# A change to a kernel

A Trainium2 kernel in raw Bass. Each change is traced through the code before it is run; then its result is given, and at the end why.

## The inputs

From the reference program:

~~~python
D_MODEL = 1024
BATCH = 1
SEQ = 512
DEPTH = 1
DN_ALPHA = (2.0 * DEPTH) ** 0.25
DN_BETA = (8.0 * DEPTH) ** -0.25
LN_EPS = 1e-5
NEG = -1e30
BIG = 1e6
POOL_WINDOWS = (2, 4, 8, 16)
POOL_GROUP = D_MODEL // 8
POOL_WIDTH = POOL_GROUP * len(POOL_WINDOWS)
NSA_HEAD_DIM = 64
NSA_HEADS = D_MODEL // 128
NSA_KV_HEADS = 2
NSA_HPG = NSA_HEADS // NSA_KV_HEADS
NSA_WIDTH = NSA_HEADS * NSA_HEAD_DIM
NSA_KV_WIDTH = 3 * 2 * NSA_KV_HEADS * NSA_HEAD_DIM
CMP_LEN = 32
CMP_STRIDE = 16
CMP_HIDDEN = 2 * NSA_HEAD_DIM
SLC_LEN = 64
SLC_TOPN = 8
WIN_LEN = 512
Q_BLOCK = 128
REL_BUCKETS = 32
REL_MAX_DIST = 128
SSD_D_INNER = D_MODEL
SSD_HEAD_DIM = 64
SSD_HEADS = SSD_D_INNER // SSD_HEAD_DIM
SSD_GROUPS = 4
SSD_HPG = SSD_HEADS // SSD_GROUPS
SSD_STATE = 128
SSD_CONV = 4
SSD_CHUNK = 128
SSD_XBC = SSD_D_INNER + 2 * SSD_GROUPS * SSD_STATE
SSD_IN_WIDTH = SSD_D_INNER + SSD_XBC + SSD_HEADS
N_EXPERTS = 16
N_EXPERT_GROUPS = 4
EXPERTS_PER_GROUP = N_EXPERTS // N_EXPERT_GROUPS
~~~

The reference program's inputs, by name, type and shape:

~~~text
x: float32 [1, 512, 1024]
ln0_g: float32 [1024]
ln0_b: float32 [1024]
w_in: float32 [1, 1024, 7976]
pool_w: float32 [1, 4, 128, 128]
pool_scale: float32 [1, 512]
cmp_k_pe: float32 [1, 32, 64]
cmp_k_w1: float32 [1, 2048, 128]
cmp_k_w2: float32 [1, 128, 64]
cmp_v_pe: float32 [1, 32, 64]
cmp_v_w1: float32 [1, 2048, 128]
cmp_v_w2: float32 [1, 128, 64]
rel_bias: float32 [32, 8]
conv_w: float32 [1, 4, 2048]
conv_b: float32 [1, 2048]
dt_bias: float32 [1, 16]
a_log: float32 [1, 16]
d_skip: float32 [1, 16]
ssd_norm_g: float32 [1, 1024]
w_br_pool: float32 [1, 512, 1024]
w_br_nsa: float32 [1, 512, 1024]
w_br_ssd: float32 [1, 1024, 1024]
w_out: float32 [1, 1024, 1024]
ln1_g: float32 [1, 1024]
ln1_b: float32 [1, 1024]
router_w: float32 [1024, 16]
router_b: float32 [16]
exp_w1: float32 [1, 16, 1024, 512]
exp_w3: float32 [1, 16, 1024, 512]
exp_w2: float32 [1, 16, 512, 1024]
ln2_g: float32 [1, 1024]
ln2_b: float32 [1, 1024]
~~~

## The kernel

This version passes the check below. Parts that the changes do not touch are left out, as marked.

~~~python
import math
from contextlib import ExitStack
import numpy as np
import concourse.bass as bass
from concourse import mybir
F32 = mybir.dt.float32
ALU = mybir.AluOpType
ACT = mybir.ActivationFunctionType
AX = mybir.AxisListType
P = 128
T = 512
D = 1024
TB = T // P
# ... lines 14 to 17 left out
HEADS, KVG, HPG, DH = 8, 2, 4, 64
BUCKETS = 32
MAX_DIST = 128
CMP_LEN, CMP_STRIDE = 32, 16
NCMP = (T - CMP_LEN) // CMP_STRIDE + 1
WINDOWS = (2, 4, 8, 16)
SG, SE, SP, SN = 4, 4, 64, 128
SH = SG * SE
NE, DE = 16, 512
FT = DE // P
SPARE = (2 * T - NE) // P
CM_PROJ = 28
# ... lines 30 to 33 left out
C_LN0G, C_LN0B, C_LN1G, C_LN1B, C_PS, C_CW, C_CB, C_NG, C_PEK, C_PEV, C_END = (
# ... lines 35 to 37 left out
R_DTB, R_ALOG, R_DSK, R_RB = 0, 16, 32, 48
def build_program(nc, x, w_cm, w_tm, w_vd, cols, rows, lnrows, fixed, onehot, table, pool_w, w1c_in, w2kv,
                  w_out, w_rt, e13, e2, out, bias_dram, xs_dram, ys_dram):
    with ExitStack() as ctx:
# ... lines 42 to 45 left out
        bank = [ctx.enter_context(nc.psum_tensor(f"bank{i}", [P, 512], F32)) for i in range(8)]
        r_mid = sb("r_mid", [P, 4096 + SLOTS * D + 4096])
        r_h, r_ring, r_qkv = (r_mid[:, a:b] for a, b in ((0, 4096), (4096, 9216), (9216, 13312)))
        r_big = sb("r_big", [P, 6 * 4096])
        r_tmp = sb("r_tmp", [P, 5632])
        r_late = sb("r_late", [P, 6144])
        r_o, r_oT, r_pool = (r_late[:, i * 2048:(i + 1) * 2048] for i in range(3))
        colv = sb("colv", [P, C_END])
        fix = sb("fix", [P, K_END])
        rowv = sb("rowv", [P, 4 * SH])
        small = sb("small", [P, 1280])
        vbd = sb("vbd", [P, KVG, HPG, DH])
        kcT = sb("kcT", [P, NCMP])
        def view(region, off, *dims):
            v = region[:, off:off + int(np.prod(dims))]
            names = "abcde"[:len(dims)]
            if len(dims) == 1:
                return v
            return v.rearrange(f"p ({' '.join(names)}) -> p {' '.join(names)}",
                               **{n: d for n, d in zip(names[1:], dims[1:])})
        hT = view(r_h, 0, KT, T)
        ring = view(r_ring, 0, SLOTS, KT, P)
        h1T = view(r_ring, 0, KT, T)
        zs = view(r_big, 0, TB, D)
        ytok = view(r_big, 4096, TB, D)
        xsT = view(r_big, 8192, 8, T)
        yT = view(r_big, 12288, 8, T)
        bcT = view(r_big, 16384, 8, T)
        strips = view(r_big, 20480, HEADS, T)
        btok = view(r_big, 20480, TB, SG, SN)
        xin = view(r_big, 0, TB, D)
        xnorm = view(r_big, 4096, TB, D)
        wz = [view(r_big, 12288, KT, 512), view(r_big, 4096, KT, 512)]
        wvd = view(r_big, 8192, KT, VD)
        w1c = view(r_big, 16384, 2, 16, P)
        wo = view(r_big, 16384, 2, KT, 512)
        qT = view(r_qkv, 0, 4, T)
        kT = [view(r_qkv, 2048, T), view(r_qkv, 2560, T)]
        vtok = view(r_qkv, 3072, TB, 2, KVG, DH)
        mT = view(r_qkv, 0, KT, T)
        tok2 = view(r_o, 0, 2, KVG, T)
        oacc = view(r_o, 0, TB, HEADS, DH)
        oT = view(r_oT, 0, 4, T)
        pcs = view(r_oT, 0, TB, HEADS, 32)
        pct = view(r_oT, 1024, 2, 2, P)
        poolT = view(r_pool, 0, 4, T)
        ident, tri, cap, aident, ones = (fix[:, k:k + P] for k in (K_ID, K_TRI, K_CAP, K_AID, K_ONE))
        rowok = fix[:, K_ROW:K_ROW + 1]
        eid = fix[:, K_EID:K_EID + NE]
        eoff = fix[:, K_EOFF:K_EOFF + NE]
        thr = fix[:, K_THR:K_THR + 3]
        spare_i = fix[:, K_SPI:K_SPI + SPARE]
        lower16 = fix[:, K_LOW16:K_LOW16 + NE * NE].rearrange("p (i j) -> p i j", i=NE)
        lower = fix[:, K_LOW:K_LOW + 16].rearrange("p (i j) -> p i j", i=4)
        invc = fix[:, K_INV:K_INV + 64].rearrange("p (g w) -> p g w", g=4)
        used = [0]
        def sm(*dims):
            n = int(np.prod(dims))
            used[0] += n
            assert used[0] <= 1280
            return view(small, used[0] - n, *dims)
        stats, mv, sdev, rstd = sm(TB, 2, 6), sm(TB, 2), sm(TB), sm(TB)
        dtx, dtm, dte, dt, dta = sm(TB, SH), sm(TB, SH), sm(TB, SH), sm(TB, SH), sm(TB, SH)
        acs, negacs, eacs, decin, cdec = sm(TB, SH), sm(TB, SH), sm(TB, SH), sm(TB, SH), sm(TB, SH)
        expa = sm(SH)
        ngate = sm(TB, 3, HEADS)
        nmax, psums = sm(2, TB, HEADS), sm(2, TB, HEADS)
        ogate = sm(3, TB, HEADS)
        cmax, csum = sm(TB, HEADS), sm(TB, HEADS)
        yss, yrt, yrs = sm(TB, SG), sm(TB, SG), sm(TB, SG)
        bvec = sm(2)
        slot_wt = sm(TB, 2)
        slot_no = sm(TB, 2).bitcast(mybir.dt.uint32)
        spare_info = sm(SPARE + 1).bitcast(mybir.dt.int32)
        onehot_sb, table_sb = r_tmp[0:BUCKETS + 1, 0:REVN], r_tmp[0:BUCKETS + 1, REVN:REVN + HEADS]
        bias_sb = r_tmp[0:HEADS, 700:700 + REVN]
        w2c = view(r_tmp, 1400, 2, DH)
        hidc = view(r_tmp, 1600, 2, KVG, NCMP)
        poolw = view(r_tmp, 1800, 4, P)
        praw = view(r_tmp, 2320, T + 16)
        pw = [view(r_tmp, 2320 + 528 * (i + 1), T + 16) for i in range(2)]
        pr = view(r_tmp, 3904, T)
# ... lines 128 to 130 left out
        osc = view(r_tmp, 4608, HEADS, DH)
        xdt = [view(r_tmp, 0, D), view(r_o, 0, D)]
        xdd = view(r_tmp, 1024, D)
        xsd = view(r_tmp, 2048, D)
# ... lines 135 to 140 left out
        n1 = view(r_tmp, 0, TB, D)
        wrt = view(r_pool, 0, KT, NE)
        lnr = view(r_late, 0, 2, D)
        ew13 = [view(r, o, 2, KT, DE) for r, o in ((r_big, 0), (r_big, 12288), (r_mid, 0))]
        ew2 = [view(r, o + 8192, FT, D) for r, o in ((r_big, 0), (r_big, 12288), (r_mid, 0))]
        xg = [view(r_late, i * D, D) for i in range(3)]
        xgT = view(r_late, 3 * D, KT, P)
        eout = view(r_late, 4 * D, D)
# ... lines 149 to 155 stand in the diff
        gt, ge = view(r_pool, 704, TB * 4, 4, 4), view(r_pool, 960, TB * 4, 4, 4)
        big16 = view(r_pool, 704, NE, NE)
        rank, gsc, grank, ing = (view(r_pool, 1216, TB * 4, 4), view(r_pool, 1280, TB, 4),
                                 view(r_pool, 1296, TB, 4), view(r_pool, 1312, TB, 4))
        lmax, lsum, wden = view(r_pool, 1328, TB), view(r_pool, 1332, TB), view(r_pool, 1336, TB)
        slot_a, slot_b = view(r_pool, 1340, TB), view(r_pool, 1344, TB)
        cnt, spn, spx = view(r_pool, 1348, NE), view(r_pool, 1364, NE), view(r_pool, 1380, NE)
        slotf, spf = view(r_pool, 1396, TB, 2), view(r_pool, 1404, SPARE + 1)
        thr_gt = view(r_pool, 1412, NE, 3)
        sp_le = view(r_pool, 1460, SPARE, NE)
        names = """ld_const ld_bias ld_cmp ld_vd ld_strip ld_poolw st_bias ld_wo ld_rt ld_ln st_out
            ln_stat ln_sd ln_rstd ln_norm ln_turned hT_act hT_dve
            proj_done act_freed dve_freed cmp_mm cmp_pe cmp_hid cmp2_mm cmp_kc cmp_vc bias_mm bias_rows zeroed
            vd_mm vd_used z_mm z_silu pool_in pool_out pool_mm pool_scaled conv_first conv_sum conv_done dv ac gp
            soft_abs soft_ln decay_a gates_e sc_mm sc_max p_done p_turned pt_copied o_mm o_read o_acc o_turned oT_copied
            cs_mm cs_sub cs_exp cs_turned cs_copied co_mm co_read gate_w
            acs_mm acs_neg acs_exp bt_turned bt_copied xt_turned xt_copied xdt_done xdd_done xsd_done
            seg_mm seg_cap seg_exp seg_done y_mm y_read st_mm st_new y_gated y_sq y_ms y_sd y_norm y_turned yT_done
            gate_mm gate_sig br_mm br_used m_add mT_done mix_mm mix_read rt_mm rt_max rt_exp comb_done
            zero_tile zeroed_x zeroed_y sel_done pos_mm slots_done ld_ln1 tok_dve tok_gp st_h x_turned xT_act xT_dve
            up_mm up_silu hid_done h_turned hidT_done dn_mm out_act out_dve st_y back_a ln2_out""".split()
        S = {n: sem(n) for n in names}
        ld_x = [sem(f"ld_x{i}") for i in range(TB)]
        ld_z = [sem(f"ld_z{i}") for i in range(2)]
        ld_ring = [sem(f"ld_ring{i}") for i in range(SLOTS)]
        ld_w13 = [sem(f"ld_w13_{i}") for i in range(3)]
# ... lines 182 to 188 stand in the diff
            if i < 12:
                return S["act_freed"], i - 1
            return S["conv_sum"], 3 * (i - 11)
        units = [(br, qb, h) for br in range(2) for qb in range(TB) for h in range(HEADS)]
        nvalid = [7 + 8 * qb for qb in range(TB)]
# ... lines 194 to 196 left out
        def _(sp):
# ... lines 198 to 200 left out
            sp.dma_start(colv[:, :], cols).then_inc(S["ld_const"], 16)
            sp.dma_start(rowv[:, :], rows.partition_broadcast(P)).then_inc(S["ld_const"], 16)
            def load_tile(i):
                if i >= SLOTS:
                    sp.wait_ge(S["proj_done"], i - SLOTS + 1)
# ... lines 206 to 209 left out
            sp.dma_start(w1c, w1c_in).then_inc(S["ld_cmp"], 16)
            sp.dma_start(w2c, w2kv).then_inc(S["ld_cmp"], 16)
            sp.dma_start(onehot_sb, onehot).then_inc(S["ld_bias"], 16)
            sp.dma_start(table_sb, table).then_inc(S["ld_bias"], 16)
            for i in range(4, 8):
                load_tile(i)
# ... lines 216 to 226 stand in the diff
            skewed = bass.AP(bias_dram.tensor, 0, [[P * (REVN + 1), HEADS], [REVN + 1, P], [1, REVN]])
# ... lines 228 to 238 stand in the diff
                sp.wait_ge(S["proj_done"], CM_PROJ)
                sp.dma_start(ring[:, s, :, :], w_cm[CM_PROJ + s].rearrange("p (k n) -> p k n", k=KT)
                             ).then_inc(ld_ring[s], 16)
            sp.wait_ge(S["y_mm"], 16)
            for half in range(2):
                sp.dma_start(wo[:, half], w_out[half]).then_inc(S["ld_wo"], 16)
            with sp.Fori(1, KT) as j:
                for s in range(BR_TILES):
# ... lines 247 to 250 left out
                    src = w_cm[bass.ds(CM_PROJ + s + j * BR_TILES, 1), :, :].rearrange("a p (k n) -> (a p) k n", k=KT)
# ... lines 252 to 258 left out
            def load_tokens(tile, buf):
                sp.dma_start(xg[buf], xs_dram[bass.ds(tile * P, P), :]).then_inc(ld_xg[buf], 16)
# ... lines 261 to 284 left out
            n_spare = sp.value_load(spare_info[0:1, SPARE:SPARE + 1], min_val=0, max_val=SPARE)
            with sp.Fori(0, SPARE) as i:
# ... lines 287 to 299 left out
        def _(pe):
            mm = nc.tensor.matmul
            tr = nc.tensor.transpose
            pe.wait_ge(S["ld_const"], 16 * NCONST)
# ... lines 304 to 308 left out
            def proj(i):
                pe.wait_ge(ld_ring[i % SLOTS], 16 * (i // SLOTS + 1))
                if i >= 2:
                    pe.wait_ge(*release(i - 2))
                for k in range(KT):
                    last = mm(bank[i % 2][:, :], ring[:, i % SLOTS, k, :], hT[:, k, :], start=(k == 0), stop=(k == KT - 1))
                last.then_inc(S["proj_done"], 1)
            pe.wait_ge(S["hT_act"], KT // 2)
            pe.wait_ge(S["hT_dve"], KT // 2)
            for i in range(8):
                proj(i)
            pe.wait_ge(S["ld_cmp"], 32)
            pe.wait_ge(S["dve_freed"], 2)
            for kv in range(2):
                for l in range(CMP_LEN // 2):
                    rhs = tok2[:, kv, :, 2 * l:2 * l + CMP_STRIDE * (NCMP - 1) + 1:CMP_STRIDE]
                    last = mm(bank[2 + kv][:, 0:KVG * NCMP].rearrange("p (g n) -> p g n", g=KVG), w1c[:, kv, l, :], rhs,
                              start=(l == 0), stop=(l == CMP_LEN // 2 - 1))
                for l in range(CMP_LEN // 2):
                    c = (C_PEK, C_PEV)[kv] + l
                    last = mm(bank[2 + kv][:, 64:65], w1c[:, kv, l, :], colv[:, c:c + 1],
                              start=(l == 0), stop=(l == CMP_LEN // 2 - 1))
                last.then_inc(S["cmp_mm"], 1)
            pe.wait_ge(S["ld_bias"], 32)
            for i in range(2):
                mm(bank[6 + i][0:HEADS, 0:REVN // 2], table_sb, onehot_sb[:, i * REVN // 2:(i + 1) * REVN // 2],
                   start=True, stop=True).then_inc(S["bias_mm"], 1)
            pe.wait_ge(S["cmp_hid"], 2)
            for g in range(KVG):
                mm(bank[4][g * DH:(g + 1) * DH, 0:NCMP], w2c[:, 0, :], hidc[:, 0, g, :], start=True, stop=True)
            for g in range(KVG):
                for h in range(HPG):
                    last = mm(bank[5][32 * h:32 * h + NCMP, g * DH:(g + 1) * DH], hidc[:, 1, g, :], w2c[:, 1, :],
                              start=True, stop=True)
            last.then_inc(S["cmp2_mm"], 1)
            pe.wait_ge(S["ld_vd"], 16)
            pe.wait_ge(S["cmp_kc"], 1)
            pe.wait_ge(S["cmp_vc"], HPG)
            for b in range(TB):
# ... lines 348 to 381 stand in the diff
                    pe.wait_ge(S["co_read"], qb)
                for g in range(KVG):
# ... lines 384 to 389 stand in the diff
                n = (qb + 1) * P
                if u >= 3:
                    pe.wait_ge(S["sc_max"], u - 2)
                mm(bank[u % 3][:, 0:n], qT[g * DH:(g + 1) * DH, i, qb * P:(qb + 1) * P], kT[br][g * DH:(g + 1) * DH, 0:n],
# ... lines 394 to 402 left out
            def values(u):
# ... lines 404 to 408 left out
                for kb in range(qb + 1):
                    last = mm(bank[5 + n % 2][:, h * DH:(h + 1) * DH], att_pt[u % 3][:, kb, :], vtok[:, kb, br, h // HPG, :],
                              start=(kb == 0), stop=(kb == qb))
                last.then_inc(S["o_mm"], 1)
            def turn_o(qb):
# ... lines 414 to 416 left out
                for ct in range(4):
                    last = tr(bank[7][:, ct * P:(ct + 1) * P], oacc[:, qb, 2 * ct:2 * ct + 2, :].rearrange("p h d -> p (h d)"), ident)
                last.then_inc(S["o_turned"], 1)
            def z_product(m):
                n, k = divmod(m, KT)
                half, b = divmod(n, TB)
                if k == 0:
                    if b == 0:
                        pe.wait_ge(ld_z[half], 16)
                    if n == 0:
                        pe.wait_ge(S["bias_rows"], 2)
                    else:
                        pe.wait_ge(S["z_silu"], n)
# ... lines 430 to 438 stand in the diff
                    scores(u)
                if 2 <= u < NU + 2:
                    turn(u - 2)
                if u >= 3:
# ... lines 443 to 456 left out
            for n in range(2 * TB):
                c, half = divmod(n, 2)
# ... lines 459 to 462 left out
                for i in range(4):
                    last = tr(bank[2 + n % 2][:, i * P:(i + 1) * P], xsT[:, half * 4 + i, c * P:(c + 1) * P], ident)
                last.then_inc(S["xt_turned"], 1)
            pe.wait_ge(S["decay_a"], 1)
            a_all = dta.rearrange("p c h -> p (c h)")
            mm(bank[4][:, 0:64], tri, a_all, start=True, stop=True)
            mm(bank[4][:, 64:128], ones, a_all, start=True, stop=True).then_inc(S["acs_mm"], 1)
            def seg(n):
# ... lines 471 to 474 left out
                for e in range(SE):
                    h = g * SE + e
                    mm(bank[n % 2][:, e * P:(e + 1) * P], dta[:, c, h:h + 1].to_broadcast([P, P]), tri, start=True, stop=True)
                mm(bank[2 + n % 2][:, 0:P], bcT[:, g, c * P:(c + 1) * P], bcT[:, 4 + g, c * P:(c + 1) * P],
                   start=True, stop=True).then_inc(S["seg_mm"], 1)
            def y_and_state(n):
# ... lines 481 to 494 left out
                if c < TB - 1:
# ... lines 496 to 498 left out
                    mm(stb[:, 0:256], btok[:, c, g, :], xdd[:, g * 256:(g + 1) * 256], start=True, stop=True).then_inc(S["st_mm"], 1)
# ... lines 500 to 638 left out
            n_spare = pe.value_load(spare_info[0:1, SPARE:SPARE + 1], min_val=0, max_val=SPARE)
            with pe.Fori(0, SPARE) as i:
# ... lines 641 to 646 left out
        def _(act):
            ac = nc.scalar.activation
            act.wait_ge(S["ln_stat"], 1)
            ac(sdev, mv[:, :, 1], ACT.Sqrt).then_inc(S["ln_sd"], 1)
            def turned_to(dst, base, g0, b0):
                for k in range(0, KT, 2):
                    act.wait_ge(S["ln_turned"], base + k + 1)
                    ac(dst[:, k, :], bank[k][:, :], ACT.Identity, scale=colv[:, g0 + k:g0 + k + 1],
                       bias=colv[:, b0 + k:b0 + k + 1]).then_inc(S["hT_act"], 1)
            act.wait_ge(S["ld_const"], 16 * NCONST)
            turned_to(hT, 0, C_LN0G, C_LN0B)
            for i in (2, 3):
                act.wait_ge(S["proj_done"], i + 1)
                ac(kT[i - 2], bank[i % 2][:, :], ACT.Copy).then_inc(S["act_freed"], 1)
            for i in range(4, 8):
                act.wait_ge(S["proj_done"], i + 1)
                ac(qT[:, i - 4, :], bank[i % 2][:, :], ACT.Copy, scale=DH ** -0.5).then_inc(S["act_freed"], 1)
            for kv in range(2):
                act.wait_ge(S["cmp_mm"], kv + 1)
                ac(bvec[:, kv:kv + 1], bank[2 + kv][:, 64:65], ACT.Copy).then_inc(S["cmp_pe"], 1)
            act.wait_ge(S["cmp_pe"], 2)
            for kv in range(2):
                ac(hidc[:, kv], bank[2 + kv][:, 0:KVG * NCMP].rearrange("p (g n) -> p g n", g=KVG), ACT.Gelu_apprx_tanh,
                   bias=bvec[:, kv:kv + 1]).then_inc(S["cmp_hid"], 1)
            act.wait_ge(S["cmp2_mm"], 1)
            ac(kcT[:, :], bank[4][:, 0:NCMP], ACT.Copy).then_inc(S["cmp_kc"], 1)
            for g in range(4):
                i = 8 + g
                act.wait_ge(S["proj_done"], i + 1)
                if g >= 1:
                    act.wait_ge(S["pool_out"], g)
                else:
                    act.wait_ge(S["zeroed"], 3)
                ac(praw[:, 16:], bank[i % 2][:, :], ACT.Copy).then_inc(S["act_freed"], 1)
            def conv_out(i):
# ... lines 682 to 689 stand in the diff
                    act.wait_ge(S["cmp_mm"], 2)
                act.wait_ge(S["proj_done"], 12 + i + 1)
                ac(dst, bank[i % 2][:, :], ACT.Identity, scale=colv[:, C_CW + 48 + i:C_CW + 49 + i],
                   bias=colv[:, C_CB + i:C_CB + i + 1]).then_inc(S["conv_first"], 1)
# ... lines 694 to 709 stand in the diff
                if u >= 3:
                    act.wait_ge(S["p_turned"], u - 2)
                ac(att_p[u % 3][:, 0:n], att_s[u % 3][:, 0:n], ACT.Exp, scale=-1.0, bias=nmax[:, br, qb, h:h + 1],
                   accum_out=psums[:, br, qb, h:h + 1]).then_inc(S["p_done"], 1)
                if u % KT == KT - 1:
# ... lines 715 to 720 stand in the diff
            for n in range(2 * TB):
                c, half = divmod(n, 2)
                act.wait_ge(S["xt_turned"], n + 1)
                ac(ytok[:, c, half * 512:(half + 1) * 512], bank[2 + n % 2][:, :], ACT.Copy).then_inc(S["xt_copied"], 1)
            act.wait_ge(S["acs_neg"], 3)
            for dst, src in ((eacs, acs), (decin, decin), (cdec, cdec)):
                ac(dst, src, ACT.Exp).then_inc(S["acs_exp"], 1)
            for n in range(16):
                act.wait_ge(S["seg_cap"], 4 * (n + 1))
                ac(segd[n % 2], segd[n % 2], ACT.Exp).then_inc(S["seg_exp"], 1)
            for c in range(TB):
                act.wait_ge(S["y_gated"], c + 1)
                for g in range(SG):
                    ac(r_qkv[:, 0:256], ytok[:, c, g * 256:(g + 1) * 256], ACT.Square, accum_out=yss[:, c, g:g + 1]).then_inc(S["y_sq"], 1)
                    act.wait_ge(S["y_sq"], c * SG + g + 1)
            act.wait_ge(S["y_ms"], 1)
            ac(yrt, yrt, ACT.Sqrt).then_inc(S["y_sd"], 1)
            for n in range(2 * TB):
                c, half = divmod(n, 2)
                act.wait_ge(S["y_turned"], n + 1)
                for i in range(4):
                    k = half * 4 + i
                    last = ac(yT[:, k, c * P:(c + 1) * P], bank[6 + n % 2][:, i * P:(i + 1) * P], ACT.Copy, scale=colv[:, C_NG + k:C_NG + k + 1])
                last.then_inc(S["yT_done"], 1)
            def sigmoids(j, first):
                for s in range(3):
# ... lines 747 to 749 left out
                    ac(gsb[s], bank[s][:, :], ACT.Sigmoid).then_inc(S["gate_sig"], 1)
# ... lines 751 to 754 left out
            for b in range(TB):
                act.wait_ge(S["mix_mm"], b + 1)
                for half in range(2):
                    last = ac(n1[:, b, half * 512:(half + 1) * 512], bank[(6, 0)[b % 2] + half][:, :], ACT.Copy)
                last.then_inc(S["mix_read"], 1)
            act.wait_ge(S["ln_stat"], 2)
            ac(sdev, mv[:, :, 1], ACT.Sqrt).then_inc(S["ln_sd"], 1)
            turned_to(h1T, KT, C_LN1G, C_LN1B)
            act.wait_ge(S["rt_max"], 1)
            ac(lg, lg, ACT.Exp).then_inc(S["rt_exp"], 1)
            def tokens_out(k, first=False):
# ... lines 766 to 768 left out
                ac(xgT[:, 0:4, :].rearrange("p k t -> p (k t)"), bank[2][:, :], ACT.Copy).then_inc(S["xT_act"], 1)
            def silu(k, first=False):
# ... lines 771 to 773 left out
                ac(upv, bank[0][:, :], ACT.Silu).then_inc(S["up_silu"], 1)
            def out_half(k, first=False):
# ... lines 776 to 778 left out
                ac(eout[:, 0:512], bank[5][:, :], ACT.Copy).then_inc(S["out_act"], 1)
# ... lines 780 to 794 left out
            n_spare = act.value_load(spare_info[0:1, SPARE:SPARE + 1], min_val=0, max_val=SPARE)
            with act.Fori(0, SPARE) as i:
# ... lines 797 to 801 left out
            ac(sdev, mv[:, :, 1], ACT.Sqrt).then_inc(S["ln_sd"], 1)
        @block.gpsimd
        def _(gp):
            g_ = nc.gpsimd
            g_.memset(praw[:, 0:16], 0.0).then_inc(S["zeroed"], 1)
# ... lines 807 to 813 stand in the diff
            gp.wait_ge(S["ld_const"], 16 * NCONST)
            for g, w in enumerate(WINDOWS):
                gp.wait_ge(S["act_freed"], 6 + g + 1)
                src, span, flip = praw, 1, 0
                while span < w:
                    dst = pw[flip]
                    g_.tensor_tensor(dst[:, 16:], src[:, 16:], src[:, 16 - span:16 - span + T], ALU.add).then_inc(S["gp"], 1)
# ... lines 821 to 823 left out
                g_.tensor_scalar(pr[:, 16:], src[:, 32:], 1.0 / w, None, ALU.mult).then_inc(S["gp"], 1)
                g_.tensor_tensor(pr[:, 0:16], src[:, 16:32], invc[:, g, :], ALU.mult).then_inc(S["gp"], 1)
                step += 2
                gp.wait_ge(S["gp"], step)
                g_.tensor_tensor(poolT[:, g, :], pr, praw[:, 16:], ALU.subtract).then_inc(S["pool_out"], 1)
                gp.wait_ge(S["pool_out"], g + 1)
            for c in range(TB):
                gp.wait_ge(S["xdt_done"], c + 1)
                if c < TB - 1:
                    if c >= 1:
                        gp.wait_ge(S["st_mm"], SG * c)
                    g_.tensor_tensor(xdd.rearrange("p (h d) -> p h d", h=SH), xdt[c % 2].rearrange("p (h d) -> p h d", h=SH),
                                     decin[:, c, :].unsqueeze(2).broadcast_to([P, SH, SP]), ALU.mult).then_inc(S["xdd_done"], 1)
                if c >= 1:
                    gp.wait_ge(S["y_gated"], c)
                g_.tensor_tensor(xsd.rearrange("p (h d) -> p h d", h=SH), ytok[:, c, :].rearrange("p (h d) -> p h d", h=SH),
                                 rowv[:, R_DSK:R_DSK + SH].unsqueeze(2).broadcast_to([P, SH, SP]), ALU.mult).then_inc(S["xsd_done"], 1)
            gp.wait_ge(S["ld_ln1"], 32)
            gp.wait_ge(S["ln_turned"], 2 * KT)
            for b in (2, 3):
                g_.tensor_tensor(n1[:, b, :], n1[:, b, :], lnr[:, 0, :], ALU.mult).then_inc(S["tok_gp"], 1)
                gp.wait_ge(S["tok_gp"], (b - 2) * 2 + 1)
                g_.tensor_tensor(n1[:, b, :], n1[:, b, :], lnr[:, 1, :], ALU.add).then_inc(S["tok_gp"], 1)
# ... lines 847 to 849 left out
            gp.wait_ge(S["zeroed_x"], 16 * (NE + SPARE))
# ... lines 851 to 854 left out
            def store(k):
                gp.wait_ge(S["out_act"], k + 1)
                gp.wait_ge(S["out_dve"], k + 1)
                g_.dma_start(ys_dram[bass.ds(k * P, P), :], eout).then_inc(S["st_y"], 16)
# ... lines 859 to 865 left out
            gp.wait_ge(S["zeroed_y"], 16 * SPARE)
            gp.sem_inc(S["back_a"], 1)
            for b in range(TB):
                for k in range(2):
                    g_.indirect_dma_start(by_token[:, b, k, :], None, ys_dram,
                                          bass.IndirectOffsetOnAxis(ap=slot_no[:, b, k:k + 1], axis=0)).then_inc(ld_back[b], 16)
        @block.vector
        def _(dve):
            v = nc.vector
            chain = [0]
            def then(ins):
                chain[0] += 1
                ins.then_inc(S["dv"], 1)
                dve.wait_ge(S["dv"], chain[0])
            def stats_of(b, halves):
                for i, half in enumerate(halves):
                    last = v.bn_stats(stats[:, b, i, :], half)
# ... lines 883 to 892 left out
            then(v.reciprocal(rstd, sdev))
            for b in range(TB):
                v.tensor_scalar(xnorm[:, b, :], xin[:, b, :], mv[:, b, 0:1], rstd[:, b:b + 1], ALU.subtract, ALU.mult).then_inc(S["ln_norm"], 1)
            def turned_to(dst, base, g0, b0):
                for k in range(1, KT, 2):
                    dve.wait_ge(S["ln_turned"], base + k + 1)
                    v.tensor_scalar(dst[:, k, :], bank[k][:, :], colv[:, g0 + k:g0 + k + 1], colv[:, b0 + k:b0 + k + 1],
                                    ALU.mult, ALU.add).then_inc(S["hT_dve"], 1)
            dve.wait_ge(S["ld_const"], 16 * NCONST)
            turned_to(hT, 0, C_LN0G, C_LN0B)
            for kv in range(2):
                dve.wait_ge(S["proj_done"], kv + 1)
                for g in range(KVG):
                    rows_g = bank[kv][g * DH:(g + 1) * DH, :]
                    v.tensor_copy(tok2[0:DH, kv, g, :], rows_g)
                    last = v.tensor_copy(tok2[DH:P, kv, g, 0:T - 1], rows_g[:, 1:T])
                last.then_inc(S["dve_freed"], 1)
            for i in range(2):
                dve.wait_ge(S["bias_mm"], i + 1)
                v.tensor_copy(bias_sb[:, i * REVN // 2:(i + 1) * REVN // 2], bank[6 + i][0:HEADS, 0:REVN // 2]).then_inc(S["bias_rows"], 1)
            dve.wait_ge(S["cmp2_mm"], 1)
            dve.wait_ge(S["zeroed"], 4)
            for h in range(HPG):
                rows_h = slice(32 * h, 32 * h + NCMP)
                v.tensor_copy(vbd[rows_h, :, h, :], bank[5][rows_h, 0:KVG * DH].rearrange("p (g d) -> p g d", g=KVG)).then_inc(S["cmp_vc"], 1)
            for b in range(TB):
                dve.wait_ge(S["vd_mm"], b + 1)
# ... lines 920 to 925 stand in the diff
                for n, back in enumerate((1, 2, 3)):
                    tap = C_CW + (3 - back) * 16 + i
                    if n:
# ... lines 929 to 973 stand in the diff
                    br, qb, h = units[u]
                    n = (qb + 1) * P
                    dve.wait_ge(S["sc_mm"], u + 1)
                    if u >= 3:
                        dve.wait_ge(S["p_done"], u - 2)
                    v.tensor_tensor_reduce(out=att_s[u % 3][:, 0:n], in0=bank[u % 3][:, 0:n], in1=strips[:, h, T - n:T],
                                           scale=-1.0, scalar=3e38, op0=ALU.add, op1=ALU.min,
# ... lines 981 to 988 left out
                if u >= 3 and units[u - 3][2] == HEADS - 1:
# ... lines 990 to 992 left out
                    then(v.reciprocal(psums[:, br, qb, :], psums[:, br, qb, :]))
                    then(v.tensor_tensor(ogate[:, 1 + br, qb, :], psums[:, br, qb, :], ngate[:, qb, 1 + br, :], ALU.mult))
                    dve.wait_ge(S["o_mm"], u - 2)
                    v.tensor_tensor(osc, bank[5 + n % 2][:, :].rearrange("p (h d) -> p h d", h=HEADS),
                                    ogate[:, 1 + br, qb, :].unsqueeze(2).broadcast_to([P, HEADS, DH]), ALU.mult).then_inc(S["o_read"], 1)
                    dve.wait_ge(S["o_read"], n + 1)
                    v.tensor_tensor(oacc[:, qb], oacc[:, qb], osc, ALU.add).then_inc(S["o_acc"], 1)
# ... lines 1000 to 1006 left out
            v.tensor_tensor(flat(decin), bank[4][:, 64:128], flat(acs), ALU.subtract).then_inc(S["acs_neg"], 1)
# ... lines 1008 to 1029 left out
            for n, (c, g) in enumerate(groups):
                if g == 0:
# ... lines 1032 to 1034 left out
                    v.tensor_tensor(xdt[c % 2].rearrange("p (h d) -> p h d", h=SH), ytok[:, c, :].rearrange("p (h d) -> p h d", h=SH),
                                    dt[:, c, :].unsqueeze(2).broadcast_to([P, SH, SP]), ALU.mult).then_inc(S["xdt_done"], 1)
# ... lines 1037 to 1068 left out
            for c in range(TB):
                y4 = ytok[:, c, :].rearrange("p (g d) -> p g d", g=SG)
                v.tensor_tensor(y4, y4, yrs[:, c, :].unsqueeze(2).broadcast_to([P, SG, 256]), ALU.mult).then_inc(S["y_norm"], 1)
# ... lines 1072 to 1092 left out
            for b in range(TB):
                v.tensor_scalar(n1[:, b, :], n1[:, b, :], mv[:, b, 0:1], rstd[:, b:b + 1], ALU.subtract, ALU.mult).then_inc(S["ln_norm"], 1)
# ... lines 1095 to 1104 left out
            v.tensor_tensor(lg, lg_in, b16(lmax), ALU.subtract).then_inc(S["rt_max"], 1)
# ... lines 1106 to 1180 left out
            def out_half(k, first=False):
# ... lines 1182 to 1184 left out
                v.tensor_copy(eout[:, 512:D], bank[6][:, :]).then_inc(S["out_dve"], 1)
# ... lines 1186 to 1250 left out
def kernel(**inputs):
# ... lines 1252 to 1305 left out
    bias_dram = nc.dram_tensor("bias_rows", (HEADS, P * (REVN + 1)), F32, kind="Internal").ap()
    xs_dram, ys_dram = (nc.dram_tensor(n, ((NE + SPARE) * P, D), F32, kind="Internal").ap() for n in ("slots_in", "slots_out"))
# ... lines 1308 to 1310 left out
~~~

## The check

Each version is built for the chip and then run in the instruction-level simulator with its race detector on. The run must end, and the outputs must be finite and agree with the reference within bounds. A version can fail by a data race, a semaphore race, a deadlock, NaN or inf, wrong values, a read of memory that it has not written, or a refusal by the build. The simulator fills memory that was never written with NaN and refuses most reads of bytes that still belong to an earlier tile.

## Change 1, to the kernel above

~~~diff
--- before.py
+++ after.py
@@ -149,7 +149,8 @@
         upv, hidv, hidT = view(r_tmp, 4096, DE), view(r_tmp, 4608, DE), view(r_tmp, 5120, FT, P)
         by_token = view(r_big, 0, TB, 2, D)
         obuf = view(r_mid, 0, TB, D)
-        zrow = view(r_big, 20480, D)
+        zeros = view(r_oT, 1536, 512)
+        zrow = zeros.unsqueeze(1).broadcast_to([P, 2, 512])
         def rv(k, *dims):
             return view(r_pool, 128 + k * 64, *(dims or (TB, NE)))
         prob, score, lg, sel, ssel, comb, pos, over, slot1 = (rv(k) for k in range(9))
@@ -182,7 +183,8 @@
         ld_w2 = [sem(f"ld_w2_{i}") for i in range(3)]
         ld_xg = [sem(f"ld_xg{i}") for i in range(3)]
         ld_back = [sem(f"ld_back{i}") for i in range(TB)]
-        NCONST, DVE_TILES = 3, (0, 1)
+        NCONST = 3
+        CMP_AT = 15
         def release(i):
             if i < 2:
                 return S["dve_freed"], i + 1
@@ -216,11 +218,6 @@
             sp.dma_start(wvd, w_vd).then_inc(S["ld_vd"], 16)
             load_tile(8)
             sp.dma_start(poolw, pool_w).then_inc(S["ld_poolw"], 16)
-            sp.wait_ge(S["zero_tile"], 1)
-            for i in range(NE + SPARE):
-                sp.dma_start(xs_dram[i * P:(i + 1) * P, :], zrow).then_inc(S["zeroed_x"], 16)
-            for i in range(NE, NE + SPARE):
-                sp.dma_start(ys_dram[i * P:(i + 1) * P, :], zrow).then_inc(S["zeroed_y"], 16)
             for i in range(9, 12):
                 load_tile(i)
             sp.wait_ge(S["bias_rows"], 2)
@@ -228,11 +225,17 @@
             sp.dma_start(skewed, bias_sb.unsqueeze(1).broadcast_to([HEADS, P, REVN])).then_inc(S["st_bias"], 16)
             sp.wait_ge(S["st_bias"], 16)
             strip_src = bass.AP(bias_dram.tensor, P - 1, [[REVN, P], [P * (REVN + 1), HEADS], [1, T]])
-            sp.wait_ge(S["zeroed_y"], 16 * SPARE)
-            sp.wait_ge(S["zeroed_x"], 16 * (NE + SPARE))
             sp.dma_start(strips, strip_src).then_inc(S["ld_strip"], 16)
             for i in range(12, CM_PROJ):
                 load_tile(i)
+                if i == 12:
+                    sp.wait_ge(S["zero_tile"], 1)
+                for n in range(2 * (i - 12), 2 * (i - 11)):
+                    if n < NE + SPARE:
+                        sp.dma_start(xs_dram[n * P:(n + 1) * P, :].rearrange("p (a n) -> p a n", a=2), zrow).then_inc(S["zeroed_x"], 16)
+                    elif n < NE + 2 * SPARE:
+                        m = n - SPARE
+                        sp.dma_start(ys_dram[m * P:(m + 1) * P, :].rearrange("p (a n) -> p a n", a=2), zrow).then_inc(S["zeroed_y"], 16)
                 if i in (14, 20):
                     sp.dma_start(wz[i // 20], w_tm[i // 20]).then_inc(ld_z[i // 20], 16)
             for s in range(BR_TILES):
@@ -348,34 +351,27 @@
                 for k in range(KT):
                     last = mm(bank[2 + b][:, 0:VD], hT[:, k, b * P:(b + 1) * P], wvd[:, k, :], start=(k == 0), stop=(k == KT - 1))
                 last.then_inc(S["vd_mm"], 1)
-            for i in range(8, CM_PROJ):
-                proj(i)
-            pe.wait_ge(S["ld_poolw"], 16)
-            for g in range(4):
-                pe.wait_ge(S["pool_out"], g + 1)
-                if g == 0:
-                    pe.wait_ge(S["vd_used"], TB)
-                mm(bank[2 + g][:, :], poolw[:, g, :], poolT[:, g, :], start=True, stop=True).then_inc(S["pool_mm"], 1)
-            pe.wait_ge(S["pool_scaled"], 4)
-            for qb in range(TB):
-                nv = nvalid[qb]
+            def cmp_scores(qb):
                 if qb == 0:
                     pe.wait_ge(S["act_freed"], 6)
-                    pe.wait_ge(S["conv_sum"], 48)
                     pe.wait_ge(S["cmp_kc"], 1)
-                if qb >= 2:
-                    pe.wait_ge(S["cs_sub"], qb - 1)
+                    pe.wait_ge(S["vd_used"], TB)
+                else:
+                    pe.wait_ge(S["cs_sub"], qb)
+                nv = nvalid[qb]
                 for h in range(HEADS):
                     g, i = divmod(h, HPG)
-                    last = mm(bank[2 * (qb % 2) + g][:, 32 * h:32 * h + nv], qT[g * DH:(g + 1) * DH, i, qb * P:(qb + 1) * P],
+                    last = mm(bank[2 + g][:, 32 * h:32 * h + nv], qT[g * DH:(g + 1) * DH, i, qb * P:(qb + 1) * P],
                               kcT[g * DH:(g + 1) * DH, 0:nv], start=True, stop=True)
                 last.then_inc(S["cs_mm"], 1)
+            def cmp_turn(qb):
                 pe.wait_ge(S["cs_exp"], qb + 1)
                 if qb >= 1:
                     pe.wait_ge(S["cs_copied"], qb)
                 for g in range(KVG):
                     last = tr(bank[4][:, g * P:(g + 1) * P], pcs[:, qb, g * HPG:(g + 1) * HPG, :].rearrange("p h n -> p (h n)"), ident)
                 last.then_inc(S["cs_turned"], 1)
+            def cmp_values(qb):
                 pe.wait_ge(S["cs_copied"], qb + 1)
                 pe.wait_ge(S["cmp_vc"], HPG)
                 if qb >= 1:
@@ -384,6 +380,16 @@
                     last = mm(bank[5][:, g * 256:(g + 1) * 256], pct[:, qb % 2, g, :], vbd[:, g, :, :].rearrange("p h d -> p (h d)"),
                               start=True, stop=True)
                 last.then_inc(S["co_mm"], 1)
+            for i in range(8, CM_PROJ):
+                proj(i)
+                qb, part = divmod(i - CMP_AT, 3)
+                if 0 <= qb < TB:
+                    (cmp_scores, cmp_turn, cmp_values)[part](qb)
+            pe.wait_ge(S["ld_poolw"], 16)
+            pe.wait_ge(S["co_read"], TB)
+            for g in range(4):
+                pe.wait_ge(S["pool_out"], g + 1)
+                mm(bank[2 + g][:, :], poolw[:, g, :], poolT[:, g, :], start=True, stop=True).then_inc(S["pool_mm"], 1)
             def scores(u):
                 br, qb, h = units[u]
                 g, i = divmod(h, HPG)
@@ -430,9 +436,8 @@
                 last = mm(bank[7][:, :], hT[:, k, b * P:(b + 1) * P], wz[half][:, k, :], start=(k == 0), stop=(k == KT - 1))
                 if k == KT - 1:
                     last.then_inc(S["z_mm"], 1)
-            pe.wait_ge(S["cs_sub"], TB)
-            pe.wait_ge(S["cs_copied"], TB)
-            pe.wait_ge(S["co_read"], TB)
+            pe.wait_ge(S["conv_sum"], 48)
+            pe.wait_ge(S["pool_scaled"], 4)
             NU = len(units)
             for u in range(NU + 3):
                 if u < NU:
@@ -682,8 +687,19 @@
                 act.wait_ge(S["conv_sum"], 3 * (i + 1))
                 dst = xsT[:, i, :] if i < 8 else bcT[:, i - 8, :]
                 ac(dst, dst, ACT.Silu).then_inc(S["conv_done"], 1)
+            act.wait_ge(S["soft_abs"], 1)
+            ac(dte, dtm, ACT.Exp, scale=-1.0).then_inc(S["ac"], 1)
+            act.wait_ge(S["ac"], 1)
+            ac(dte, dte, ACT.Ln, bias=1.0).then_inc(S["soft_ln"], 1)
+            ac(expa, rowv[:, R_ALOG:R_ALOG + SH], ACT.Exp).then_inc(S["soft_ln"], 1)
+            ac(ngate, ngate, ACT.Exp, scale=-1.0).then_inc(S["gates_e"], 1)
             for i in range(16):
                 dst = xsT[:, i, :] if i < 8 else bcT[:, i - 8, :]
+                qb, part = divmod(12 + i - CMP_AT, 3)
+                if 0 <= qb < TB and part == 1:
+                    act.wait_ge(S["cs_sub"], qb + 1)
+                    v = pcs[:, qb, :, 0:nvalid[qb]]
+                    ac(v, v, ACT.Exp).then_inc(S["cs_exp"], 1)
                 if i == 0:
                     act.wait_ge(S["vd_mm"], TB)
                 if i == 8:
@@ -694,16 +710,6 @@
                 if i >= 1:
                     conv_out(i - 1)
             conv_out(15)
-            act.wait_ge(S["soft_abs"], 1)
-            ac(dte, dtm, ACT.Exp, scale=-1.0).then_inc(S["ac"], 1)
-            act.wait_ge(S["ac"], 1)
-            ac(dte, dte, ACT.Ln, bias=1.0).then_inc(S["soft_ln"], 1)
-            ac(expa, rowv[:, R_ALOG:R_ALOG + SH], ACT.Exp).then_inc(S["soft_ln"], 1)
-            ac(ngate, ngate, ACT.Exp, scale=-1.0).then_inc(S["gates_e"], 1)
-            for qb in range(TB):
-                act.wait_ge(S["cs_sub"], qb + 1)
-                v = pcs[:, qb, :, 0:nvalid[qb]]
-                ac(v, v, ACT.Exp).then_inc(S["cs_exp"], 1)
             for u, (br, qb, h) in enumerate(units):
                 n = (qb + 1) * P
                 act.wait_ge(S["sc_max"], u + 1)
@@ -715,6 +721,8 @@
                     half, b = divmod(u // KT, TB)
                     act.wait_ge(S["z_mm"], u // KT + 1)
                     ac(zs[:, b, half * 512:(half + 1) * 512], bank[7][:, :], ACT.Silu).then_inc(S["z_silu"], 1)
+            act.wait_ge(S["zeroed_x"], 16 * (NE + SPARE))
+            act.wait_ge(S["zeroed_y"], 16 * SPARE)
             for qb in range(TB):
                 act.wait_ge(S["o_turned"], qb + 1)
                 ac(oT[:, :, qb * P:(qb + 1) * P], bank[7][:, :].rearrange("p (a b) -> p a b", a=4), ACT.Copy).then_inc(S["oT_copied"], 1)
@@ -807,7 +815,7 @@
             g_.memset(pw[0][:, 0:16], 0.0).then_inc(S["zeroed"], 1)
             g_.memset(pw[1][:, 0:16], 0.0).then_inc(S["zeroed"], 1)
             g_.memset(vbd[:, :, :, :], 0.0).then_inc(S["zeroed"], 1)
-            g_.memset(zrow, 0.0).then_inc(S["zero_tile"], 1)
+            g_.memset(zeros, 0.0).then_inc(S["zero_tile"], 1)
             g_.memset(pcs, 0.0).then_inc(S["zeroed"], 1)
             step = 0
             gp.wait_ge(S["zeroed"], 3)
@@ -920,6 +928,45 @@
                 v.tensor_copy(vtok[:, b].rearrange("p r g d -> p (r g d)"), bank[2 + b][:, 0:2 * P])
                 v.tensor_tensor(dtx[:, b, :], bank[2 + b][:, 2 * P:2 * P + SH], rowv[:, R_DTB:R_DTB + SH], ALU.add)
                 v.tensor_copy(ngate[:, b].rearrange("p r h -> p (r h)"), bank[2 + b][:, 2 * P + SH:VD]).then_inc(S["vd_used"], 1)
+            v.scalar_tensor_tensor(out=dtm, in0=dtx, scalar=-1.0, in1=dtx, op0=ALU.mult, op1=ALU.max).then_inc(S["soft_abs"], 1)
+            dve.wait_ge(S["soft_ln"], 2)
+            then(v.scalar_tensor_tensor(out=dt, in0=dtx, scalar=0.0, in1=dte, op0=ALU.max, op1=ALU.add))
+            v.scalar_tensor_tensor(out=dta, in0=dt, scalar=-1.0, in1=expa.unsqueeze(1).broadcast_to([P, TB, SH]),
+                                   op0=ALU.mult, op1=ALU.mult).then_inc(S["decay_a"], 1)
+            dve.wait_ge(S["gates_e"], 1)
+            then(v.tensor_scalar(ngate, ngate, 1.0, None, ALU.add))
+            then(v.reciprocal(ngate, ngate))
+            def cmp_scores(qb):
+                nv = nvalid[qb]
+                z0 = T - P - qb * P + CMP_LEN - 1
+                if qb == 0:
+                    dve.wait_ge(S["ld_strip"], 16)
+                    dve.wait_ge(S["zeroed"], 5)
+                dve.wait_ge(S["cs_mm"], qb + 1)
+                s3 = pcs[:, qb, :, 0:nv]
+                for g in range(KVG):
+                    hs = slice(g * HPG, (g + 1) * HPG)
+                    last = v.tensor_tensor(s3[:, hs, :], bank[2 + g][:, 0:256].rearrange("p (h n) -> p h n", h=HEADS)[:, hs, 0:nv],
+                                           strips[:, hs, z0:z0 + CMP_STRIDE * (nv - 1) + 1:CMP_STRIDE], ALU.add)
+                then(last)
+                then(v.tensor_reduce(cmax[:, qb, :], s3, AX.X, ALU.max))
+                v.tensor_tensor(s3, s3, cmax[:, qb, :].unsqueeze(2).broadcast_to([P, HEADS, nv]), ALU.subtract).then_inc(S["cs_sub"], 1)
+            def cmp_turn(qb):
+                dve.wait_ge(S["cs_exp"], qb + 1)
+                then(v.tensor_reduce(csum[:, qb, :], pcs[:, qb, :, 0:nvalid[qb]], AX.X, ALU.add))
+                then(v.reciprocal(csum[:, qb, :], csum[:, qb, :]))
+                gate = ngate[:, qb, 0, :]
+                if qb == 0:
+                    then(v.tensor_scalar(gate, gate, rowok, None, ALU.mult))
+                then(v.tensor_tensor(ogate[:, 0, qb, :], gate, csum[:, qb, :], ALU.mult))
+                dve.wait_ge(S["cs_turned"], qb + 1)
+                if qb >= 2:
+                    dve.wait_ge(S["co_mm"], qb - 1)
+                v.tensor_copy(pct[:, qb % 2].rearrange("p g n -> p (g n)"), bank[4][:, 0:256]).then_inc(S["cs_copied"], 1)
+            def cmp_values(qb):
+                dve.wait_ge(S["co_mm"], qb + 1)
+                v.tensor_tensor(oacc[:, qb], bank[5][:, :].rearrange("p (h d) -> p h d", h=HEADS),
+                                ogate[:, 0, qb, :].unsqueeze(2).broadcast_to([P, HEADS, DH]), ALU.mult).then_inc(S["co_read"], 1)
             for i in range(16):
                 dst = xsT[:, i, :] if i < 8 else bcT[:, i - 8, :]
                 dve.wait_ge(S["conv_first"], i + 1)
@@ -929,45 +976,12 @@
                         dve.wait_ge(S["conv_sum"], 3 * i + n)
                     v.scalar_tensor_tensor(out=dst[:, back:], in0=bank[i % 2][:, 0:T - back], scalar=colv[:, tap:tap + 1],
                                            in1=dst[:, back:], op0=ALU.mult, op1=ALU.add).then_inc(S["conv_sum"], 1)
+                qb, part = divmod(12 + i - CMP_AT, 3)
+                if 0 <= qb < TB:
+                    (cmp_scores, cmp_turn, cmp_values)[part](qb)
             for g in range(4):
                 dve.wait_ge(S["pool_mm"], g + 1)
                 v.tensor_scalar(poolT[:, g, :], bank[2 + g][:, :], colv[:, C_PS + g:C_PS + g + 1], None, ALU.mult).then_inc(S["pool_scaled"], 1)
-            v.scalar_tensor_tensor(out=dtm, in0=dtx, scalar=-1.0, in1=dtx, op0=ALU.mult, op1=ALU.max).then_inc(S["soft_abs"], 1)
-            dve.wait_ge(S["soft_ln"], 2)
-            then(v.scalar_tensor_tensor(out=dt, in0=dtx, scalar=0.0, in1=dte, op0=ALU.max, op1=ALU.add))
-            v.scalar_tensor_tensor(out=dta, in0=dt, scalar=-1.0, in1=expa.unsqueeze(1).broadcast_to([P, TB, SH]),
-                                   op0=ALU.mult, op1=ALU.mult).then_inc(S["decay_a"], 1)
-            dve.wait_ge(S["gates_e"], 1)
-            then(v.tensor_scalar(ngate, ngate, 1.0, None, ALU.add))
-            then(v.reciprocal(ngate, ngate))
-            dve.wait_ge(S["ld_strip"], 16)
-            dve.wait_ge(S["zeroed"], 5)
-            for qb in range(TB):
-                nv = nvalid[qb]
-                z0 = T - P - qb * P + CMP_LEN - 1
-                dve.wait_ge(S["cs_mm"], qb + 1)
-                s3 = pcs[:, qb, :, 0:nv]
-                for g in range(KVG):
-                    hs = slice(g * HPG, (g + 1) * HPG)
-                    last = v.tensor_tensor(s3[:, hs, :], bank[2 * (qb % 2) + g][:, 0:256].rearrange("p (h n) -> p h n", h=HEADS)[:, hs, 0:nv],
-                                           strips[:, hs, z0:z0 + CMP_STRIDE * (nv - 1) + 1:CMP_STRIDE], ALU.add)
-                then(last)
-                then(v.tensor_reduce(cmax[:, qb, :], s3, AX.X, ALU.max))
-                v.tensor_tensor(s3, s3, cmax[:, qb, :].unsqueeze(2).broadcast_to([P, HEADS, nv]), ALU.subtract).then_inc(S["cs_sub"], 1)
-                dve.wait_ge(S["cs_exp"], qb + 1)
-                then(v.tensor_reduce(csum[:, qb, :], s3, AX.X, ALU.add))
-                then(v.reciprocal(csum[:, qb, :], csum[:, qb, :]))
-                gate = ngate[:, qb, 0, :]
-                if qb == 0:
-                    then(v.tensor_scalar(gate, gate, rowok, None, ALU.mult))
-                then(v.tensor_tensor(ogate[:, 0, qb, :], gate, csum[:, qb, :], ALU.mult))
-                dve.wait_ge(S["cs_turned"], qb + 1)
-                if qb >= 2:
-                    dve.wait_ge(S["co_mm"], qb - 1)
-                v.tensor_copy(pct[:, qb % 2].rearrange("p g n -> p (g n)"), bank[4][:, 0:256]).then_inc(S["cs_copied"], 1)
-                dve.wait_ge(S["co_mm"], qb + 1)
-                v.tensor_tensor(oacc[:, qb], bank[5][:, :].rearrange("p (h d) -> p h d", h=HEADS),
-                                ogate[:, 0, qb, :].unsqueeze(2).broadcast_to([P, HEADS, DH]), ALU.mult).then_inc(S["co_read"], 1)
             NU = len(units)
             for u in range(NU + 3):
                 if u < NU:
~~~

### Trace

1. Hunks in order.
- `zrow` moves from `r_big` 20480 to `zeros = view(r_oT, 1536, 512)`, read twice through a step-0 dim.
- `DVE_TILES` goes, and `CMP_AT = 15` arrives.
- SP: the 23 + 7 zero fills move into the loop over tiles 12..27, and their two SP waits go.
- PE: the compressed branch is split into `cmp_scores`, `cmp_turn` and `cmp_values`, placed among `proj(15)`..`proj(26)` on banks 2, 3, 4, 5. Pool matmuls follow. The waits before the main loop become `conv_sum` 48 and `pool_scaled` 4.
- ACT: the softplus/gate block moves ahead of the conv loop, the exps move inside it, and `zeroed_x`/`zeroed_y` waits come before `oT`.
- GpSimd: the memset targets `zeros`.
- DVE: the softplus/gate block moves directly behind the `vd` loop, and the compressed parts go into the conv loop.

2. Does `zeros` share bytes? `pcs` is 4·8·32 = 1024 words at 0, `pct` is 2·2·128 = 512 at 1024, and `zeros` is 1536..2048. The three are disjoint. `oT` covers all 2048. Its only printed writer is ACT, now behind `zeroed_x` 368 and `zeroed_y` 112. Lines 128 to 130 are left out, so what lies in them is not seen.

3. Fill counts: SPARE = 1008 // 128 = 7. Tile i=12 gives n=0,1; i=19 gives 14,15; i=27 gives 30,31. n below 23 goes to xs (23 fills), and 23..29 give m = 16..22 in ys (7 fills). n = 30 and 31 match neither branch. The totals 16·23 and 16·7 equal what is waited for. Source and destination are both [128, 2, 512], and the DMA page allows a source to repeat. `zero_tile` is waited for at i == 12, before the first fill.

4. Who orders the fills with later DRAM writes? GpSimd waits for `zeroed_x` 368 before lines 851 to 854. Spare results reach `ys_dram` through `store(k)`, which waits for `out_act`. ACT increments that only after its own `zeroed_y` wait, so the path is closed even though GpSimd's own `zeroed_y` wait comes after the stores. The old SP waits protected `strips` at 20480 from the old `zrow`; those bytes no longer coincide.

5. Deadlock across PE, ACT and DVE? `release(i-2)` for `proj(15)` is `conv_sum` 6, so conv tile 1 is done. PE then runs `cmp_scores(0)` on `act_freed` 6, `cmp_kc` 1 and `vd_used` 4. DVE at i=3 does conv 3 (`conv_first` 4, from `proj_done` 16), then part 0 on `cs_mm` 1, giving `cs_sub` 1. ACT at i=4 has (0, 1): it waits for `cs_sub` 1, gives `cs_exp` 1, then waits for `proj_done` 17. `proj(16)` needs `conv_sum` 9, already there. PE's `cmp_turn(0)` meets `cs_exp` 1, and DVE at i=4 copies and gives `cs_copied` 1. `proj(17)` needs `conv_sum` 12, given at i=3. DVE at i=5 meets `co_mm` 1.
Middle trip: `proj(18)` needs 15, then `cmp_scores(1)` waits for `cs_sub` 1; ACT i=7 waits for `cs_sub` 2, which DVE gives at i=6.
Last trip: PE 24, 25, 26 and DVE 12, 13, 14 for qb=3. No cycle appears. `ld_strip` is issued before tile 12 on SP and depends on `bias_rows` only, so it arrives.

6. Can the moved softplus block deadlock? DVE waits for `soft_ln` 2 before conv. ACT first copies four pool tiles, needing `proj_done` 9..12. `proj(8)`..`proj(11)` need `act_freed` 5..8, and ACT's copies need `pool_out`, made by GpSimd from `act_freed`. DVE is not in that loop, so ACT arrives.

7. PSUM banks. Banks 2..5 held the `vd` outputs; `vd_used` 4 covers them. Bank 2+g is rewritten for qb after `cs_sub` qb, which follows the DVE reads of the banks. Bank 4 waits for `cs_copied`, bank 5 for `co_read`. Row groups 0 and 64 of the scores write different banks, 2 and 3. The pool matmuls wait for `co_read` 4. The main loop's banks 0 and 1 are protected by `conv_sum` 48, and 2..5 by `pool_scaled` 4. Bank 7 keeps its `bias_rows` wait. Nothing is left open here.

8. `oacc` lies over `tok2` in `r_o`. The first `oacc` write follows `co_mm` 1, later on PE than the `tok2` matmuls, so it is ordered.

9. New neighbours on DVE at the head of the moved block. The loop ends for b=3 with:
`v.tensor_tensor(dtx[:, b, :], bank[2 + b]..., rowv..., ALU.add)`
`v.tensor_copy(ngate[:, b]...).then_inc(S["vd_used"], 1)`
and the next line is now
`v.scalar_tensor_tensor(out=dtm, in0=dtx, scalar=-1.0, in1=dtx, ...)`.
The reader takes all of `dtx`, [128, 4, 16], `dtx[:, 3, :]` included. Is there a wait on a completion of the `dtx` writes? The `dtx` write carries no increment. `vd_used` would stand behind it in order, but DVE never waits for `vd_used` here. The last DVE wait is `vd_mm` 4, a PE increment made before `dtx[:, 3, :]` was written. No cross-engine chain returns to DVE either: the first one, `soft_ln` 2, comes after the read.

10. Did the old placement close it? Between writer and reader stood the conv loop, with `dve.wait_ge(S["conv_sum"], 3 * i + n)`. DVE waited there for increments of its own later instructions, which its in-order queue finishes after the `dtx` writes. The move takes the reader ahead of all those waits. The VectorE page of the Trainium skill says the DRAIN does not make a same-engine read-after-write safe without a semaphore. It does add that one intervening op removed the stale read in its measurements, and the `ngate` copy does intervene. So silicon may return right numbers, but the access remains unordered by any semaphore. Elsewhere the kernel treats this as a requirement: `then(...)` waits after each chained DVE op, and GpSimd and ACT wait on their own counts too.

11. The rest of the block: `dt` is read after `then`, `expa` after `soft_ln` 2, and `ngate` after `gates_e` 1. ACT's read of `ngate` follows `soft_abs`, later in DVE order than the copies. `cmp_scores` uses `then(last)` before the reduction, `cmp_turn` reads `pcs` after `cs_exp`, and `dta` has no early DVE reader printed. Only the `dtx` read lacks a wait.

12. Weighing. The counts, schedule, banks and zero source hold. One fault stands: DVE reads `dtx` for `soft_abs` with no semaphore between it and the writes just before. The gap is in the program order itself, so a detector that asks for semaphore order would meet it on every schedule, early in the run. The doubt is whether it accepts a same-engine pair with one op between. The forecast is a data race on `dtx`.

Verdict before the run: it fails with a data race (chance of passing: 17 in 100).

### Result

The version failed with a data race.

~~~text
RaceCondition: Single-core race (core 0)
READ(small) without proper synchronization with prior op WRITE(small) which is DVE instruction #39, but this READ is only synchronized with DVE instructions through #37.
Prior Instruction I-3805 : DVE TensorTensor out=[dt.float32@small_set+64:[[1280, 128], [1, 16]]] in=[dt.float32@bank2_set+256:[[512, 128], [1, 16]], dt.float32@rowv_set:[[64, 128], [1, 16]]] op=AluOpType.add 
Current Instruction I-3819 : DVE TensorScalarPtr out=[dt.float32@small_set+128:[[1280, 128], [1, 64]]] in=[dt.float32@small_set+64:[[1280, 128], [1, 64]], -1, dt.float32@small_set+64:[[1280, 128], [1, 64]]] op0=AluOpType.mult reverse0=False op1=AluOpType.max reverse1=False apply_transpose=False is_tensor_scalar_addr=False is_scalar_tensor_tensor=True is_tensor_tensor_scan=False negate_second_output=False  update:S[soft_abs]++1
~~~

## Trying a fix

Step 9 found it. WRITE #39, from `bank2_set+256` into `small_set+64`, is `dtx[:, 0, :]`; I-3819 reads all 64 columns, ordered only through #37. So all four `dtx` writes are unordered, not only b=3. A wait for `vd_used` 4 before the `soft_abs` line covers them.

~~~diff
--- before.py
+++ after.py
@@ -929,4 +929,5 @@
                 v.tensor_tensor(dtx[:, b, :], bank[2 + b][:, 2 * P:2 * P + SH], rowv[:, R_DTB:R_DTB + SH], ALU.add)
                 v.tensor_copy(ngate[:, b].rearrange("p r h -> p (r h)"), bank[2 + b][:, 2 * P + SH:VD]).then_inc(S["vd_used"], 1)
+            dve.wait_ge(S["vd_used"], TB)
             v.scalar_tensor_tensor(out=dtm, in0=dtx, scalar=-1.0, in1=dtx, op0=ALU.mult, op1=ALU.max).then_inc(S["soft_abs"], 1)
             dve.wait_ge(S["soft_ln"], 2)
~~~

Each `vd_used` increment sits on the `ngate` copy behind that tile's `dtx` write in DVE's in-order queue, so count 4 orders all four writes before the read. DVE issues all four increments before the wait, so no deadlock comes with it, and no count changes. The remaining risk is a second fault later in the run, in the interleaved compressed branch or in left-out lines that share bytes with `zeros`; the printed waits there look complete. Chance of passing: 86 in 100.

The patched version passed the check.

The pass confirms the cause in the simulator: with `vd_used` 4 awaited, the reported race is gone and no second fault shows; the patched version was not run on a chip. The patch cures the fault. The fourth increment stands on the `ngate` copy directly behind the last `dtx` write, so beyond the writes that the read of all of `dtx` needs, the wait takes in only that copy. It gives up no part of the change, and the printed lines show no other place to mend.

## Why change 1 failed

The deciding rule is the checker's: a VectorE read of what the same engine wrote needs a semaphore wait, direct or through another engine, on a completion at or behind the write, or an explicit drain between them, and program order does not count. Before the change the conv loop's `dve.wait_ge(S["conv_sum"], 3 * i + n)`, on completions of later DVE instructions, gave that order. A chip would likely read correctly, since at least one DVE op stands between each `dtx` write and the read; not run.

The trace in hindsight. Step 9 decided it: it names the unincremented write, the read of all of `dtx` and the missing wait. It looks at trip b = 3, while the message reports the write of b = 0; the missing wait is the same. Step 10 correctly names the `conv_sum` waits that covered it before.

Step 5 is false in one place: `ld_strip` "depends on `bias_rows` only". SP also waits for `st_bias` 16, and `load_tile(9)` to `load_tile(11)` come before it with `proj_done` waits. The conclusion survives, since those tiles need nothing from the compressed branch. The counts hold on recount: SPARE 7, fills 23 and 7, `conv_sum` 6, 9, 12, 15.

Step 2 left lines 128 to 130 open. The result settles step 12's doubt: intervening DVE ops do not satisfy the checker, since the reported pair has ten between. The patched version's pass supports the no-deadlock finding and the fill placement, in the simulator only.

To carry over. When a block of raw Bass on VectorE is moved ahead of waits that stood between it and its producer on the same engine, list the semaphore waits of the skipped code that covered the writes it reads, and look for a remaining wait, direct or through another engine, on a completion at or behind the last of them.
